# Reordering of the matmuls inside the shared weight-chunk product routine on the tensor engine

A Trainium2 kernel in raw Bass, reviewed for correctness before it was run.

## The reference

~~~python
import math
import functools
import jax
import jax.numpy as jnp
from jax import lax
import numpy as np
D_MODEL = 2048
BATCH = 1
SEQ = 256
DEPTH = 1
DEC_BATCH = 8
DEC_SEQ = 8
PAST_LEN = 256
PAGE_SIZE = 128
HEAD_DIM = 128
N_HEADS = D_MODEL // HEAD_DIM
N_ATT_HEADS = N_HEADS // 2
N_GDN_HEADS = N_HEADS - N_ATT_HEADS
W_ATT = N_ATT_HEADS * HEAD_DIM
W_GDN = N_GDN_HEADS * HEAD_DIM
D_IN = 3 * W_ATT + 4 * W_GDN + 2 * N_GDN_HEADS
MOBA_BLOCK = 256
MOBA_TOP_K = 3
Q_CHUNK = 16
GDN_CONV = 4
GDN_CHUNK = 64
D_FF = 256 * ((8 * D_MODEL // 3 + 255) // 256)
FFN_CONV = 3
NUM_BUCKETS = 32
MAX_DISTANCE = 128
EPS = 1e-6
NEG = -1e30
kernel_name = 'hymba_gdn_moba_convffn_step'
def _rmsnorm(x, w):
    x32 = x.astype(jnp.float32)
    y = x32 * lax.rsqrt(jnp.mean(x32 * x32, axis=-1, keepdims=True) + EPS)
    return (y * w.astype(jnp.float32)).astype(x.dtype)
def _l2norm(x):
    return x * lax.rsqrt(jnp.sum(x * x, axis=-1, keepdims=True) + 1e-6)
def _causal_dwconv(u, w, prev):
    t = u.shape[1]
    ext = jnp.concatenate([prev.astype(u.dtype), u], axis=1)
    y = ext[:, 0:t] * w[0]
    for j in range(1, w.shape[0]):
        y = y + ext[:, j:j + t] * w[j]
    return y, ext[:, t:]
def _rel_bucket(dist):
    n = jnp.maximum(dist, 0)
    max_exact = NUM_BUCKETS // 2
    nf = jnp.maximum(n, 1).astype(jnp.float32)
    large = max_exact + (jnp.log(nf / max_exact) / math.log(MAX_DISTANCE / max_exact)
                         * (NUM_BUCKETS - max_exact)).astype(jnp.int32)
    large = jnp.minimum(large, NUM_BUCKETS - 1)
    return jnp.where(n < max_exact, n, large)
def _moba_core(q, q_pos, k_own, v_own, own_pos, rel_bias, sel=None):
    scale = HEAD_DIM ** -0.5
    lo = jnp.einsum('bqhd,bkhd->bqhk', q, k_own).astype(jnp.float32) * scale
    b_own = rel_bias[_rel_bucket(q_pos[:, None] - own_pos[None, :])].astype(jnp.float32)
    lo = lo + jnp.transpose(b_own, (0, 2, 1))[None]
    causal = (own_pos[None, :] <= q_pos[:, None])[None, :, None, :]
    lo = jnp.where(causal, lo, NEG)
    if sel is None:
        p = jax.nn.softmax(lo, axis=-1).astype(v_own.dtype)
        return jnp.einsum('bqhk,bkhd->bqhd', p, v_own)
    k_sel, v_sel, sel_pos, sel_ok = sel
    ls = jnp.einsum('bqhd,bqhsd->bqhs', q, k_sel).astype(jnp.float32) * scale
    hidx = jnp.arange(q.shape[2])[:, None]
    ls = ls + rel_bias[_rel_bucket(q_pos[None, :, None, None] - sel_pos), hidx].astype(jnp.float32)
    ls = jnp.where(sel_ok, ls, NEG)
    n_s = ls.shape[-1]
    p = jax.nn.softmax(jnp.concatenate([ls, lo], axis=-1), axis=-1).astype(v_own.dtype)
    return (jnp.einsum('bqhs,bqhsd->bqhd', p[..., :n_s], v_sel)
            + jnp.einsum('bqhk,bkhd->bqhd', p[..., n_s:], v_own))
def _select_blocks(q, means, cur, n_sel):
    s = jnp.einsum('bqhd,bjhd->bqhj', q.astype(jnp.float32), means)
    valid = jnp.arange(means.shape[1])[None, None, None, :] < cur[None, :, None, None]
    s = jnp.where(valid, s, NEG)
    _, idx = lax.top_k(s, n_sel)
    ok = jnp.arange(n_sel)[None, None, None, :] < cur[None, :, None, None]
    return idx, jnp.broadcast_to(ok, idx.shape)
def _moba_prompt(q, k, v, rel_bias):
    b, s, h, d = q.shape
    nb = -(-s // MOBA_BLOCK)
    pad = nb * MOBA_BLOCK - s
    kb = jnp.pad(k, ((0, 0), (0, pad), (0, 0), (0, 0))).reshape(b, nb, MOBA_BLOCK, h, d)
    vb = jnp.pad(v, ((0, 0), (0, pad), (0, 0), (0, 0))).reshape(b, nb, MOBA_BLOCK, h, d)
    n_sel = min(MOBA_TOP_K, nb - 1)
    n_chunks = s // Q_CHUNK
    qc = q.reshape(b, n_chunks, Q_CHUNK, h, d).swapaxes(0, 1)
    blk_off = jnp.arange(MOBA_BLOCK)
    bidx = jnp.arange(b)[:, None, None, None]
    hidx = jnp.arange(h)[None, None, :, None]
    if n_sel > 0:
        means = kb[:, :nb - 1].astype(jnp.float32).sum(axis=2) / MOBA_BLOCK
    def one_chunk(args):
        c, q_c = args
        q_pos = c * Q_CHUNK + jnp.arange(Q_CHUNK)
        blk = (c * Q_CHUNK) // MOBA_BLOCK
        k_own = lax.dynamic_index_in_dim(kb, blk, axis=1, keepdims=False)
        v_own = lax.dynamic_index_in_dim(vb, blk, axis=1, keepdims=False)
        own_pos = blk * MOBA_BLOCK + blk_off
        sel = None
        if n_sel > 0:
            idx, ok = _select_blocks(q_c, means, q_pos // MOBA_BLOCK, n_sel)
            k_sel = kb[bidx, idx, :, hidx].reshape(b, Q_CHUNK, h, n_sel * MOBA_BLOCK, d)
            v_sel = vb[bidx, idx, :, hidx].reshape(b, Q_CHUNK, h, n_sel * MOBA_BLOCK, d)
            sel_pos = (idx[..., None] * MOBA_BLOCK + blk_off).reshape(b, Q_CHUNK, h, -1)
            sel_ok = jnp.broadcast_to(ok[..., None], idx.shape + (MOBA_BLOCK,)).reshape(b, Q_CHUNK, h, -1)
            sel = (k_sel, v_sel, sel_pos, sel_ok)
        return _moba_core(q_c, q_pos, k_own, v_own, own_pos, rel_bias, sel)
    out = lax.map(one_chunk, (jnp.arange(n_chunks), qc))
    return out.swapaxes(0, 1).reshape(b, s, h, d)
def _moba_sample(q, k_new, v_new, cache_k, cache_v, page_table, rel_bias):
    db, t, h, d = q.shape
    n_pages = page_table.shape[1]
    past = n_pages * PAGE_SIZE
    ppb = MOBA_BLOCK // PAGE_SIZE
    cur = past // MOBA_BLOCK
    q_pos = past + jnp.arange(t)
    first_own_page = cur * ppb
    n_own_past = n_pages - first_own_page
    if n_own_past > 0:
        pt = page_table[:, first_own_page:]
        k_own = jnp.concatenate([cache_k[pt].reshape(db, n_own_past * PAGE_SIZE, h, d), k_new], axis=1)
        v_own = jnp.concatenate([cache_v[pt].reshape(db, n_own_past * PAGE_SIZE, h, d), v_new], axis=1)
    else:
        k_own, v_own = k_new, v_new
    own_pos = cur * MOBA_BLOCK + jnp.arange(k_own.shape[1])
    n_sel = min(MOBA_TOP_K, cur)
    if n_sel == 0:
        return _moba_core(q, q_pos, k_own, v_own, own_pos, rel_bias)
    page_sums = lax.map(lambda j: cache_k[page_table[:, j]].astype(jnp.float32).sum(axis=1),
                        jnp.arange(cur * ppb))
    means = page_sums.swapaxes(0, 1).reshape(db, cur, ppb, h, d).sum(axis=2) / MOBA_BLOCK
    idx, ok = _select_blocks(q, means, q_pos // MOBA_BLOCK, n_sel)
    pidx = jnp.arange(db)[:, None, None, None, None]
    hidx = jnp.arange(h)[None, None, :, None, None]
    page_off = jnp.arange(ppb)
    row_off = jnp.arange(PAGE_SIZE)
    def one_tok(args):
        q_t, idx_t, ok_t, pos_t = args
        q_t, idx_t, ok_t = q_t[:, None], idx_t[:, None], ok_t[:, None]
        logical = idx_t[..., None] * ppb + page_off
        phys = page_table[pidx, logical]
        k_sel = cache_k[phys, :, hidx].reshape(db, 1, h, n_sel * MOBA_BLOCK, d)
        v_sel = cache_v[phys, :, hidx].reshape(db, 1, h, n_sel * MOBA_BLOCK, d)
        sel_pos = (logical[..., None] * PAGE_SIZE + row_off).reshape(db, 1, h, -1)
        sel_ok = jnp.broadcast_to(ok_t[..., None, None], logical.shape + (PAGE_SIZE,)).reshape(db, 1, h, -1)
        o = _moba_core(q_t, pos_t[None], k_own, v_own, own_pos, rel_bias, (k_sel, v_sel, sel_pos, sel_ok))
        return o[:, 0]
    out = lax.map(one_tok, (q.swapaxes(0, 1), idx.swapaxes(0, 1), ok.swapaxes(0, 1), q_pos))
    return out.swapaxes(0, 1)
def _gated_delta_chunked(q, k, v, g, beta, s0, chunk):
    b, t, h, _ = q.shape
    dv = v.shape[-1]
    n = t // chunk
    def blocks(x):
        x = x.reshape((b, n, chunk, h) + x.shape[3:])
        return jnp.moveaxis(x, (1, 3), (0, 2))
    incl = jnp.tri(chunk, dtype=bool)
    strict = jnp.tri(chunk, k=-1, dtype=bool)
    eye = jnp.eye(chunk, dtype=jnp.float32)
    def step(s, xs):
        qc, kc, vc, gc, bc = xs
        cg = jnp.cumsum(gc, axis=-1)
        decay = jnp.exp(jnp.where(incl, cg[..., :, None] - cg[..., None, :], -jnp.inf))
        kk = jnp.einsum('bhid,bhjd->bhij', kc, kc)
        lower = eye + jnp.where(strict, bc[..., :, None] * decay * kk, 0.0)
        eg = jnp.exp(cg)
        rhs = bc[..., None] * vc - (bc * eg)[..., None] * jnp.einsum('bhcd,bhde->bhce', kc, s)
        u = lax.linalg.triangular_solve(lower, rhs, left_side=True, lower=True, unit_diagonal=True)
        qk = jnp.einsum('bhid,bhjd->bhij', qc, kc) * decay
        o = eg[..., None] * jnp.einsum('bhcd,bhde->bhce', qc, s) + jnp.einsum('bhij,bhje->bhie', qk, u)
        g_last = cg[..., -1]
        k_dec = kc * jnp.exp(g_last[..., None] - cg)[..., None]
        s_new = jnp.exp(g_last)[..., None, None] * s + jnp.einsum('bhcd,bhce->bhde', k_dec, u)
        return s_new, o
    s, o = lax.scan(step, s0, (blocks(q), blocks(k), blocks(v), blocks(g), blocks(beta)))
    o = jnp.moveaxis(o, (0, 2), (1, 3)).reshape(b, t, h, dv)
    return o, s
def _gated_deltanet(qkv, z, a, b_logit, conv_w, conv_prev, a_log, dt_bias, norm_w, s0):
    bsz, t, _ = qkv.shape
    qkv_c, conv_new = _causal_dwconv(qkv, conv_w, conv_prev)
    qkv_c = jax.nn.silu(qkv_c.astype(jnp.float32))
    q = qkv_c[..., 0:W_GDN].reshape(bsz, t, N_GDN_HEADS, HEAD_DIM)
    k = qkv_c[..., W_GDN:2 * W_GDN].reshape(bsz, t, N_GDN_HEADS, HEAD_DIM)
    v = qkv_c[..., 2 * W_GDN:3 * W_GDN].reshape(bsz, t, N_GDN_HEADS, HEAD_DIM)
    q = _l2norm(q) * HEAD_DIM ** -0.5
    k = _l2norm(k)
    beta = jax.nn.sigmoid(b_logit.astype(jnp.float32))
    g = -jnp.exp(a_log.astype(jnp.float32)) * jax.nn.softplus(a.astype(jnp.float32) + dt_bias.astype(jnp.float32))
    chunk = GDN_CHUNK if t % GDN_CHUNK == 0 else t
    o, s = _gated_delta_chunked(q, k, v, g, beta, s0.astype(jnp.float32), chunk)
    zg = jax.nn.silu(z.astype(jnp.float32)).reshape(bsz, t, N_GDN_HEADS, HEAD_DIM)
    o = o * lax.rsqrt(jnp.mean(o * o, axis=-1, keepdims=True) + EPS) * norm_w.astype(jnp.float32) * zg
    return o.reshape(bsz, t, W_GDN).astype(qkv.dtype), s.astype(s0.dtype), conv_new
def _conv_ffn(h, w_up, conv_w, conv_b, w_down, prev):
    u = h @ w_up
    u, new_prev = _causal_dwconv(u, conv_w, prev)
    gate, val = jnp.split(u + conv_b, 2, axis=-1)
    return (jax.nn.silu(gate) * val) @ w_down, new_prev
def _layer(x, gdn_s0, gdn_conv_prev, ffn_conv_prev, attend, rms_mix_w, w_in, gdn_conv_w, gdn_a_log,
           gdn_dt_bias, gdn_norm_w, w_out, rms_ffn_w, w_up, ffn_conv_w, ffn_conv_b, w_down):
    b, t, _ = x.shape
    p = _rmsnorm(x, rms_mix_w) @ w_in
    q_att = p[..., 0:W_ATT].reshape(b, t, N_ATT_HEADS, HEAD_DIM)
    k_att = p[..., W_ATT:2 * W_ATT].reshape(b, t, N_ATT_HEADS, HEAD_DIM)
    v_att = p[..., 2 * W_ATT:3 * W_ATT].reshape(b, t, N_ATT_HEADS, HEAD_DIM)
    o = 3 * W_ATT
    qkv_gdn = p[..., o:o + 3 * W_GDN]
    o += 3 * W_GDN
    z = p[..., o:o + W_GDN]
    o += W_GDN
    a = p[..., o:o + N_GDN_HEADS]
    o += N_GDN_HEADS
    b_logit = p[..., o:o + N_GDN_HEADS]
    att = attend(q_att, k_att, v_att).reshape(b, t, W_ATT)
    gdn, s_new, gconv_new = _gated_deltanet(qkv_gdn, z, a, b_logit, gdn_conv_w, gdn_conv_prev,
                                            gdn_a_log, gdn_dt_bias, gdn_norm_w, gdn_s0)
    x = x + jnp.concatenate([att, gdn], axis=-1) @ w_out
    f, fconv_new = _conv_ffn(_rmsnorm(x, rms_ffn_w), w_up, ffn_conv_w, ffn_conv_b, w_down, ffn_conv_prev)
    return x + f, k_att, v_att, s_new, gconv_new, fconv_new
def setup_inputs(seed: int = 0) -> dict:
    key = jax.random.key(seed)
    ks = jax.random.split(key, 24)
    f32 = jnp.float32
    n_pages = PAST_LEN // PAGE_SIZE
    n_pool = (5 * DEC_BATCH * n_pages + 3) // 4
    def nrm(k, shape, s):
        return jax.random.normal(k, shape, f32) * s
    page_table = jax.random.permutation(ks[4], n_pool)[:DEC_BATCH * n_pages].reshape(DEC_BATCH, n_pages).astype(jnp.int32)
    dt = jnp.exp(jax.random.uniform(ks[12], (DEPTH, N_GDN_HEADS), f32, math.log(1e-3), math.log(1e-1)))
    return {
        'x_prompt': nrm(ks[0], (BATCH, SEQ, D_MODEL), 1.0),
        'x_sample': nrm(ks[1], (DEC_BATCH, DEC_SEQ, D_MODEL), 1.0),
        'cache_k': nrm(ks[2], (DEPTH, n_pool, PAGE_SIZE, N_ATT_HEADS, HEAD_DIM), 1.0),
        'cache_v': nrm(ks[3], (DEPTH, n_pool, PAGE_SIZE, N_ATT_HEADS, HEAD_DIM), 1.0),
        'page_table': page_table,
        'state_gdn': nrm(ks[5], (DEPTH, DEC_BATCH, N_GDN_HEADS, HEAD_DIM, HEAD_DIM), 0.1),
        'state_gdn_conv': nrm(ks[6], (DEPTH, DEC_BATCH, GDN_CONV - 1, 3 * W_GDN), 1.0),
        'state_ffn_conv': nrm(ks[7], (DEPTH, DEC_BATCH, FFN_CONV - 1, 2 * D_FF), 1.0),
        'rms_mix_w': 1.0 + nrm(ks[8], (DEPTH, D_MODEL), 0.02),
        'w_in': nrm(ks[9], (DEPTH, D_MODEL, D_IN), D_MODEL ** -0.5),
        'gdn_conv_w': nrm(ks[10], (DEPTH, GDN_CONV, 3 * W_GDN), GDN_CONV ** -0.5),
        'gdn_a_log': jnp.log(jax.random.uniform(ks[11], (DEPTH, N_GDN_HEADS), f32, 1.0, 16.0)),
        'gdn_dt_bias': dt + jnp.log(-jnp.expm1(-dt)),
        'gdn_norm_w': 1.0 + nrm(ks[13], (DEPTH, HEAD_DIM), 0.02),
        'w_out': nrm(ks[14], (DEPTH, D_MODEL, D_MODEL), D_MODEL ** -0.5),
        'rms_ffn_w': 1.0 + nrm(ks[15], (DEPTH, D_MODEL), 0.02),
        'w_up': nrm(ks[16], (DEPTH, D_MODEL, 2 * D_FF), D_MODEL ** -0.5),
        'ffn_conv_w': nrm(ks[17], (DEPTH, FFN_CONV, 2 * D_FF), FFN_CONV ** -0.5),
        'ffn_conv_b': nrm(ks[18], (DEPTH, 2 * D_FF), 0.02),
        'w_down': nrm(ks[19], (DEPTH, D_FF, D_MODEL), D_FF ** -0.5),
        'rel_bias': nrm(ks[20], (NUM_BUCKETS, N_ATT_HEADS), 0.5),
        'final_norm_w': 1.0 + nrm(ks[21], (D_MODEL,), 0.02),
    }
def reference(x_prompt, x_sample, cache_k, cache_v, page_table, state_gdn, state_gdn_conv, state_ffn_conv,
              rms_mix_w, w_in, gdn_conv_w, gdn_a_log, gdn_dt_bias, gdn_norm_w, w_out, rms_ffn_w, w_up,
              ffn_conv_w, ffn_conv_b, w_down, rel_bias, final_norm_w):
    b = x_prompt.shape[0]
    dt = x_prompt.dtype
    xp, xs = x_prompt, x_sample
    kp_l, vp_l, sp_l, gcp_l, fcp_l = [], [], [], [], []
    ks_l, vs_l, ss_l, gcs_l, fcs_l = [], [], [], [], []
    attend_p = functools.partial(_moba_prompt, rel_bias=rel_bias)
    for l in range(DEPTH):
        wl = (rms_mix_w[l], w_in[l], gdn_conv_w[l], gdn_a_log[l], gdn_dt_bias[l], gdn_norm_w[l], w_out[l],
              rms_ffn_w[l], w_up[l], ffn_conv_w[l], ffn_conv_b[l], w_down[l])
        xp, kp, vp, sp, gcp, fcp = _layer(
            xp, jnp.zeros((b, N_GDN_HEADS, HEAD_DIM, HEAD_DIM), dt),
            jnp.zeros((b, GDN_CONV - 1, 3 * W_GDN), dt), jnp.zeros((b, FFN_CONV - 1, 2 * D_FF), dt),
            attend_p, *wl)
        attend_s = functools.partial(_moba_sample, cache_k=cache_k[l], cache_v=cache_v[l],
                                     page_table=page_table, rel_bias=rel_bias)
        xs, ks_, vs_, ss, gcs, fcs = _layer(xs, state_gdn[l], state_gdn_conv[l], state_ffn_conv[l], attend_s, *wl)
        kp_l.append(kp); vp_l.append(vp); sp_l.append(sp); gcp_l.append(gcp); fcp_l.append(fcp)
        ks_l.append(ks_); vs_l.append(vs_); ss_l.append(ss); gcs_l.append(gcs); fcs_l.append(fcs)
    y_prompt = _rmsnorm(xp, final_norm_w)
    y_sample = _rmsnorm(xs, final_norm_w)
    return (y_prompt, y_sample,
            jnp.stack(kp_l), jnp.stack(vp_l), jnp.stack(sp_l), jnp.stack(gcp_l), jnp.stack(fcp_l),
            jnp.stack(ks_l), jnp.stack(vs_l), jnp.stack(ss_l), jnp.stack(gcs_l), jnp.stack(fcs_l))
_drawn_inputs = setup_inputs
def setup_inputs(seed=0):
    import zlib
    import numpy as np
    out = dict(_drawn_inputs(seed))
    spreads = {}
    factors = {'gdn_norm_w': 6.364, 'rms_ffn_w': 2.745, 'ffn_conv_b': 4.121, 'final_norm_w': 2.765}
    for name, (base, spread) in spreads.items():
        noise = np.random.default_rng([zlib.crc32(name.encode()), seed]).standard_normal(out[name].shape)
        drawn = base * np.exp(spread * noise) if base else spread * noise
        out[name] = jnp.asarray(drawn.astype(out[name].dtype))
    for name, factor in factors.items():
        out[name] = (out[name] * factor).astype(out[name].dtype)
    return out
~~~

## The kernel before

This version passed the check below.

Parts that the change does not touch are left out, as marked.

~~~python
import math
import numpy as np
import concourse.bass as bass
from concourse import mybir
F32 = mybir.dt.float32
F32R = mybir.dt.float32r
I32 = mybir.dt.int32
ACT = mybir.ActivationFunctionType
ALU = mybir.AluOpType
AX = mybir.AxisListType
P = 128
DM = 2048
KT = DM // P
SEQ, DB, DT = 256, 8, 8
NS = DB * DT
TOK = SEQ + NS
NH = 8
W = NH * P
DIN = 7 * W + 2 * NH
DFF = 5632
FT = DFF // P
NBK = 32
NEG = -1e30
EPS = 1e-6
SCALE = P ** -0.5
CQ = 4
CC = 256
RING = 4
BLK = 32
LEVELS = [1, 2, 4, 8, 16]
CONST_COLS = {}
def constants():
# ... lines 33 to 58 left out
    nf = np.maximum(n, 1).astype(np.float32)
    half = NBK // 2
    large = half + (np.log(nf / np.float32(half)) / np.float32(math.log(128 / half)) * half).astype(np.int32)
    bucket = np.where(n < half, n, np.minimum(large, NBK - 1))
    parts["bucket"] = np.concatenate([bucket[None, :] == np.arange(NBK)[:, None], np.zeros((P - NBK, 3 * P))], 0)
    at = 0
# ... lines 65 to 68 left out
CONSTS = constants()
PHASES = [("g0", 8, 4), ("g1", 8, 4), ("a0", 6, 4), ("a1", 6, 4), ("wg", 8, 2),
          ("wa0", 8, 1), ("wa1", 8, 1)]
OUT_ROWS = {"wg": 2, "wa0": 0, "wa1": 1}
LAST_PAIRS = (0, 1, 4, 5, 6, 7, 2, 3)
UP_ROWS = (0, 2, 3, 1)
# ... lines 75 to 83 left out
CHUNKS = chunk_list()
NC1 = len(CHUNKS)
FIRST = {}
# ... lines 87 to 89 left out
PER = {name: per for name, _, per in PHASES}
PAIRS = [(n, p) for n, ps, _ in PHASES for p in range(ps)]
def pair_index(name, p):
    return PAIRS.index((name, p))
KINDS_A = (1, 2, 0)
# ... lines 95 to 109 left out
ROOT_AT = 6
LATE = {0: 3, 1: 1}
# ... lines 112 to 117 left out
STATE_HEADS = (1, 2, 3, 0)
STATE_SLOTS = (1, 2, 0, 1)
# ... lines 120 to 184 left out
def att_steps(g):
# ... lines 186 to 199 left out
    for q in range(2):
        for b in range(4 * q, 4 * q + 4):
# ... lines 202 to 213 left out
            s = [x for x in s if x]
            if ("P", "PV", g, 0) in s and ("G", "pv", g, 4) not in s:
                s += [("G", "pv", g, 4 + j) for j in range(4)]
    s += [("V", "SS", g, 1), ("A", "SE", g, 1), ("V", "SN", g, 1), ("P", "PT", g, 1), ("A", "PT", g, 1), ("P", "PV", g, 1),
# ... lines 218 to 224 left out
LENGTH = {
# ... lines 226 to 234 left out
AHEAD = {"P": 0, "A": -1, "V": -1, "G": -4}
PACE = {"P": 0.85, "A": 1, "V": 1, "G": 1}
SPREAD = {"delta": 1.4, "attention": 1.25}
PARTS = 4
LO_LATER = 8
EARLY_A = ("hk", "hb", "pk", "pv", "kv")
# ... lines 241 to 247 left out
def schedule():
    slots = {(c, r): [] for c in range(-1, NC1) for r in range(PARTS)}
    slots[-1, 0] = setup_steps()
    slots[0, 2] += quarter_turns(2)
# ... lines 252 to 274 left out
    for c in range(NC1):
        for r in range(PARTS):
            at += 40 / PARTS
            while i < len(chain):
                x, first = chain[i]
                if first > c or ready > at:
                    break
                slots[c, r].append(x)
# ... lines 283 to 288 left out
                while i < len(chain) and chain[i][0][0] != "P" and chain[i][1] <= c:
# ... lines 290 to 292 left out
                    i += 1
            for until, last in ((FIRST["a0"] + 3, ("G", "so", 0, 3)), (FIRST["a1"] + 3, ("G", "so", 1, 3)),
                                (FIRST["wa1"] - 1, chain[-1][0])):
                end = order.index(last) + 1
                if (c, r) == (until, 0 if until < FIRST["wg"] else PARTS - 1) and i < end:
                    slots[c, r] += order[i:end]
                    i = end
                    ready = at
    for g in range(2):
        slots[FIRST["wg"] - 5 + 2 * g, PARTS - 1] += [("A", "mg", g), ("V", "mg", g)]
    slots[FIRST["wa0"] + 1, 0].append(("A", "fload"))
    slots[FIRST["wa1"] - 1, PARTS - 1] += [("A", "ma", 1), ("V", "ma", 1), ("G", "fz")]
    steps = ffn_param_steps()
    for n in range(5):
        slots[FIRST["wa1"] + 1 + n, 0] += steps[2 * n:2 * n + 2]
    return slots
SLOTS = schedule()
TRANSFERS = {"rbcopy", "si", "s2", "so", "gs", "hk", "kv", "pk", "pv"}
# ... lines 311 to 319 left out
TALLY = tallies()
NGA = 28
NB = FT // 4
NLOOP = (NB - 1) // 2
NROWS = 3
# ... lines 325 to 332 left out
def down_start(blk):
    return blk * 24 + (NC1 + 16 + 16) if not (isinstance(blk, int) and blk == NB - 1) else NC1 + 16 + 24 * (NB - 1)
def heads(ap, n):
    return ap[:, 0:4 * n].rearrange("p (h n) -> p h n", h=4)
def build(nc, I, O):
# ... lines 338 to 348 left out
    sp_ = Span(base)
    raw = sp_.put("w_raw", [P, RING, CQ, CC])
    whi = sp_.put("w_hi", [P, RING, CQ, CC], F32R)
    wlo = sp_.put("w_lo", [P, RING, CQ, CC], F32R)
    xres = sp_.put("x_res", [P, KT, TOK])
    yo_at = sp_.at
# ... lines 355 to 384 left out
    S = m.put("state", [P, 4, P])
# ... lines 386 to 450 left out
    rb_dram = nc.dram_tensor("rb_scratch", (NH, 3 * P), F32, kind="Internal").ap()
    rb_copies = nc.dram_tensor("rb_copies", (NH, P, 3 * P), F32, kind="Internal").ap()
    psA = nc.alloc_psum_tensor("ps_proj", [P, 4, 512], F32)
    psB = nc.alloc_psum_tensor("ps_small", [P, 4, 512], F32)
    b0, b1, b2, b3 = (psB[:, i, :] for i in range(4))
    def C(name, n=P, m_=None):
        at, width = CONST_COLS[name]
        return cst[0:n, at:at + (width if m_ is None else m_)]
    cols = {}
    at = 0
# ... lines 461 to 465 left out
    assert at <= 704
    def sm(name, n=P, lo=0, hi=None):
        a0, width = cols[name]
        return small[0:n, a0 + lo:a0 + (width if hi is None else hi)]
    def diagonal(ap):
        return ap.rearrange("p (j x) -> p j x", j=4)[:, :, 0:P].rearrange("p j (h t) -> p j h t", h=4)[:, :, :, 0:DT]
# ... lines 472 to 484 left out
    def sem(name):
        sems[name] = nc.alloc_semaphore(name)
# ... lines 487 to 505 left out
    f = {k: sem("ffn_" + k) for k in ("evac", "pad", "conv", "silu", "h", "hhi", "hlo", "add", "tap")}
    fin = {k: sem("fin_" + k) for k in ("sq", "sqs", "ss", "ms", "mt", "mr", "r", "w", "t", "ev", "half", "x7", "y0", "y1", "out", "nt", "ne", "no")}
    links = {"V": 0, "A": 0, "G": 0}
    def link(e, E, ins):
# ... lines 510 to 512 left out
    def after(e, *key):
        e.wait_ge(done[key[0]], TALLY[key])
    def of_sample(name, u, lo, hi):
        return small[NS:2 * NS, cols[name][0] + lo:cols[name][0] + hi] if u == 2 else sm(name, unit(u)[0], lo, hi)
    def out_rows(u):
        return slice(NS, 2 * NS) if u == 2 else slice(0, P)
# ... lines 519 to 532 left out
    def of_unit(name, n, u):
        return sm(name, n, 4 * u, 4 * u + 4)
    def state(slot):
        return ssm2[:, :, :] if slot == 2 else ssm[:, slot]
    def sample_heads(g, kind, j):
        return reg[g][:, 4 * kind:4 * kind + 4, SEQ + 32 * j:SEQ + 32 * j + 32].rearrange("p h (r t) -> p h r t", r=4)
# ... lines 539 to 543 left out
    def chunk_source(c):
        name, p, q, per = CHUNKS[c]
        if name[0] == "w":
            k0 = (q + OUT_ROWS[name]) * CQ
            col = out_pair(name, p) * CC
            return w_out[k0 * P:(k0 + CQ) * P, col:col + CC].rearrange("(k p) n -> p k n", p=P)
        kind, _ = tile_of(name, p, 0)
        g = int(name[1])
        col = (3 * W if name[0] == "g" else 0) + kind * W + g * 512 + (p % 2) * CC
        return w_in[q * CQ * P:(q + 1) * CQ * P, col:col + CC].rearrange("(k p) n -> p k n", p=P)
    block = nc.Block()
    with block:
        @block.sync
        def _(sp):
            def load(slot, src, use):
                sp.dma_start(raw[:, slot], src).then_inc(raw_in[slot], 16)
            prompt = I["x_prompt"][0].rearrange("(t p) d -> p t d", p=P)
            sample = I["x_sample"].rearrange("b t d -> (b t) d")
# ... lines 562 to 580 left out
            def up_source(i, q):
                pp_, kind, kq = q // 8, (q // 4) % 2, UP_ROWS[q % 4]
                rows = w_up[kq * CQ * P:(kq + 1) * CQ * P, :].rearrange("(k p) n -> p k n", p=P)
                return rows[:, :, bass.DynSlice(i * 512 + kind * DFF + pp_ * CC, CC)]
            def down_source(i, d):
# ... lines 586 to 594 left out
            for it in range(NLOOP):
                for t in range(48):
                    half, q = t // 24, t % 24
                    stream(it * 48 + (c + t), None)
                    i = it * 2 + half
                    load(t % RING, up_source(i + 1, q) if q < 16 else down_source(i, q - 16), None)
            c += 48 * NLOOP
# ... lines 602 to 616 left out
        def _(act):
            def finish(ins):
                ins.then_inc(done["A"], 1)
            def hi_part(c, slot, use):
                act.wait_ge(raw_in[slot], use * 16 + 16)
                if not isinstance(c, int) or c >= RING:
                    act.wait_ge(mm_done, c - RING + 1)
                act.activation(whi[:, slot], raw[:, slot], ACT.Copy).then_inc(hi_done, 1)
            def silu_z(n):
                name, p = PAIRS[n]
# ... lines 627 to 657 left out
            def step(x):
# ... lines 659 to 677 left out
                elif name == "xh":
                    i, q = k
                    if i == 0:
                        after(act, "V", *(("xr", 1, q) if q else ("rows",)))
                        after(act, "A", "xr", 2, q)
                    for kk_ in (4 * q + 2 * i, 4 * q + 2 * i + 1):
                        ins = act.activation(xhi[:, kk_, :], xres[:, kk_, :], ACT.Copy, scale=pT[:, 96 + kk_:97 + kk_])
                    finish(ins)
                elif name == "xr":
# ... lines 687 to 822 left out
            def square2(p):
                act.wait_ge(add_done, 16 + p + 1)
                if p >= 2:
                    act.wait_ge(sqs2, p - 1)
                k0 = 2 * out_pair("wa1", p)
                act.activation(sqb[:, p % 2], xres[:, k0:k0 + 2, :], ACT.Square).then_inc(sq2, 1)
            def weighed_hi(p):
                k0 = 2 * out_pair("wa1", p)
                if p >= 6:
                    act.wait_ge(mm_done, NC1)
                for kk_ in (k0, k0 + 1):
                    ins = act.activation(xhi[:, kk_, :], xres[:, kk_, :], ACT.Copy, scale=pT[:, 112 + kk_:113 + kk_])
                ins.then_inc(xn_h, 1)
            act.dma_start(prow[0:96, 0, :], I["gdn_conv_w"][0].rearrange("m (f c) -> (m f) c", c=P)).then_inc(prow_in, 16)
# ... lines 837 to 850 left out
            for c in range(NC1):
                if c:
                    hi_part(c + 3, (c + 3) % RING, (c + 3) // RING)
                for n, (name, p) in enumerate(PAIRS[:NGA]):
                    if c - 1 == end_chunk(n) and name[0] == "g" and p >= 6:
                        silu_z(n)
                    if c - 3 == end_chunk(n) and name[0] == "g" and p < 6:
                        silu(n)
                for r in range(PARTS):
                    for x in SLOTS[c, r]:
                        if x[0] == "A":
                            step(x)
                    for n, (name, p) in enumerate(PAIRS[:NGA]):
                        if name[0] == "g" and p < 6 and (c - end_chunk(n) - 1, r) == (0, 1):
                            first_tap(n)
                if wa_pair(c - 1) is not None:
                    square2(wa_pair(c - 1))
                    if wa_pair(c - 1) < 6:
# ... lines 869 to 893 left out
            for it in range(NLOOP):
                for t in range(48):
                    half, q = t // 24, t % 24
                    hi_part(it * 48 + (c + t + 3), (t + 3) % RING, it * 12 + (c + t + 3) // RING)
                    if it == 0 and t < 4:
                        for q_ in (16 + 2 * t, 17 + 2 * t):
                            f_events(0, q_, 0)
                    f_events(it * 2 + (1 + half), q, (1 + half) % 2)
            c += 48 * NLOOP
            def new_rows_out(r):
# ... lines 904 to 950 left out
        def _(dve):
# ... lines 952 to 955 left out
            def tt(out, a_, b_, op):
                return dve.tensor_tensor(out, a_, b_, op)
            def lo_part(c, slot):
                dve.wait_ge(hi_done, c + 1)
                dve.tensor_tensor(wlo[:, slot], raw[:, slot], whi[:, slot].bitcast(F32), ALU.subtract).then_inc(lo_done, 1)
            def evac(n):
                name, p = PAIRS[n]
# ... lines 963 to 1003 left out
            def add_pair(m_):
# ... lines 1005 to 1007 left out
                bank = 2 * (n % 2)
                k0 = 2 * out_pair(name, p)
                x = xres[:, k0:k0 + 2, :]
                tt(x, psA[:, bank:bank + 2, 0:TOK], x, ALU.add).then_inc(add_done, 1)
            def weighed_lo(p):
                k0 = 2 * out_pair("wa1", p)
                dve.wait_ge(xn_h, p + 1)
                for kk_ in (k0, k0 + 1):
                    ins = dve.scalar_tensor_tensor(out=xlo[:, kk_, :], in0=xres[:, kk_, :], scalar=pT[:, 112 + kk_:113 + kk_],
                                                   in1=xhi[:, kk_, :].bitcast(F32), op0=ALU.mult, op1=ALU.subtract)
                ins.then_inc(xn_l, 1)
            def blocks_turn(out, in_, n):
                return dve.transpose(out[0:n].rearrange("p h c -> p (h c)"), in_[0:n].rearrange("p h c -> p (h c)"))
            def step(x):
# ... lines 1022 to 1055 left out
                elif name == "xl":
                    i, q = k
                    after(dve, "A", "xh", i, q)
                    for kk_ in (4 * q + 2 * i, 4 * q + 2 * i + 1):
                        ins = dve.scalar_tensor_tensor(out=xlo[:, kk_, :], in0=xres[:, kk_, :], scalar=pT[:, 96 + kk_:97 + kk_],
                                                       in1=xhi[:, kk_, :].bitcast(F32), op0=ALU.mult, op1=ALU.subtract)
                    finish(ins)
                elif name == "wab":
# ... lines 1064 to 1121 left out
                elif name == "gt":
# ... lines 1123 to 1126 left out
                    upto = over_heads(C("upto" if u < 2 else "upto8", n, n), 4)
                    hi, lo = gates(u)
                    tt(hi[0:n, :, 0:n], upto, over_free(per_head("ghi", n, u, g), n), ALU.mult)
                    finish(tt(lo[0:n, :, 0:n], upto, over_free(per_head("glo", n, u, g), n), ALU.mult))
                elif name == "dm":
                    g, u = k
# ... lines 1133 to 1331 left out
            for c in range(NC1):
# ... lines 1333 to 1339 left out
                for n, (name, p) in enumerate(PAIRS):
                    if n < NGA and c - 1 == end_chunk(n):
                        evac(n)
                for r in range(PARTS):
                    for x in SLOTS[c, r]:
                        if x[0] == "V":
                            step(x)
                    for n, (name, p) in enumerate(PAIRS[:NGA]):
                        tap = PARTS * (c - end_chunk(n) - 1) + r
                        if name[0] == "g" and p < 6 and tap % 2 == 1 and 1 < tap < 8:
                            conv(n, tap // 2)
                if wa_pair(c - 2) is not None:
                    weighed_lo(wa_pair(c - 2))
            lo_part(NC1 + 2, (NC1 + 2) % RING)
# ... lines 1354 to 1362 left out
            def f_evac(blk, r):
                n, kind = blk * 4 + r, r % 2
                dve.wait_ge(mm_done, block_start(blk) + 4 * r + 4)
                if not isinstance(n, int) or n >= 2:
                    dve.wait_ge(f["conv"], n - 1)
                two = psA[:, 2 * kind:2 * kind + 2, 0:TOK]
# ... lines 1369 to 1374 left out
            def f_conv(blk, r, part):
# ... lines 1376 to 1378 left out
                if part != 1:
# ... lines 1380 to 1382 left out
                    dve.tensor_scalar(fnewT[:, ft:ft + 2, 2:18].rearrange("p f (b r) -> p f b r", b=DB),
                                      fue[:, kind, :, 2 + SEQ:338].rearrange("p j (b s) -> p j b s", b=DB)[:, :, :, 8:10],
                                      1.0, None, ALU.mult)
                tiles = (0, 1) if part is None else (part,)
                for tap in (2, 1, 0):
                    for j in tiles:
# ... lines 1389 to 1399 left out
            def f_hidden(blk, r):
                wv = blk * 2 + r // 2
                dve.wait_ge(f["silu"], wv + 1)
                dve.wait_ge(f["conv"], blk * 4 + r + 1)
                if not isinstance(wv, int) or wv >= 2:
                    dve.wait_ge(f["hhi"], wv - 1)
                tt(hf[:, r // 2, :, 0:SEQ], facc[:, 0, :, 0:SEQ], facc[:, 1, :, 0:SEQ], ALU.mult)
# ... lines 1407 to 1441 left out
            for it in range(NLOOP):
                for t in range(48):
                    half, q = t // 24, t % 24
                    blk = it * 2 + (1 + half)
                    if q >= 17:
                        f_add(blk - 1, q - 17)
                    lo_part(it * 48 + (c + t + 3), (t + 3) % RING)
                    if it == 0 and t < 4:
                        for q_ in (16 + 2 * t, 17 + 2 * t):
                            f_events(0, q_, 0)
                    f_events(blk, q, (1 + half) % 2)
                    if t in (23, 47):
                        f_add(blk - 1, 7)
            c += 48 * NLOOP
            def weigh(p):
                dve.wait_ge(f["add"], 8 * (NB - 1) + p + 3)
                if p >= 4:
                    dve.wait_ge(fin["t"], 3 * ((p - 4) // 2 + 1))
                for j in range(2):
                    kk_ = 2 * p + j
                    ins = dve.tensor_scalar(xn[:, p // 2 % 2, 2 * (p % 2) + j, :], xres[:, kk_, :],
                                            pT[:, 128 + kk_:129 + kk_], None, ALU.mult)
                ins.then_inc(fin["w"], 1)
            def weigh_tile(kk_):
                return dve.tensor_scalar(xn[:, kk_ // 4 % 2, kk_ % 4, :], xres[:, kk_, :], pT[:, 128 + kk_:129 + kk_], None, ALU.mult)
            dve.memset(sm("tmp", P, 0, 1), 1.0 / DM).then_inc(fin["mt"], 1)
            for d in range(8):
                if d:
                    f_add(NB - 1, d - 1)
                if d + 3 < 8:
                    lo_part(c + d + 3, (d + 3) % RING)
                if d:
                    weigh(d - 1)
            for j in range(2):
                if j:
                    dve.wait_ge(mm_done, down_start(NB - 1) + 8)
                else:
                    dve.wait_ge(fin["half"], 1)
                tt(xres[:, 14 + j, :], psB[:, 2 + j, 0:TOK], xres[:, 14 + j, :], ALU.add).then_inc(fin["x7"], 1)
                dve.wait_ge(fin["x7"], j + 1)
                ins = weigh_tile(14 + j)
            ins.then_inc(fin["w"], 1)
            dve.wait_ge(fin["ss"], 1)
            for t in range(3):
                ins = dve.tensor_scalar(sm("ssx", P, t, t + 1), token_sum(t), 1.0, EPS, ALU.mult, ALU.add)
            ins.then_inc(fin["ms"], 1)
            dve.wait_ge(fin["mr"], 1)
            dve.reciprocal(sm("rsx"), sm("ssx")).then_inc(fin["r"], 1)
            dve.wait_ge(fin["r"], 1)
            dve.wait_ge(fin["ev"], 9)
            def scale(rows, t, at_, src=None):
                out = yo[rows, t, at_]
                return dve.tensor_scalar(out, out if src is None else src, small[rows, cols["rsx"][0] + t:cols["rsx"][0] + t + 1], None, ALU.mult)
            every, low, high = slice(0, P), slice(0, NS), slice(NS, P)
            scale(every, 0, slice(0, 1024)).then_inc(fin["y0"], 1)
            scale(every, 0, slice(1024, 1536))
            dve.wait_ge(fin["t"], 10)
            scale(every, 0, slice(1536, 2048), psA[:, 0, :]).then_inc(fin["y0"], 1)
            scale(low, 2, slice(0, 1024)).then_inc(fin["y0"], 1)
            scale(high, 2, slice(0, 512))
            dve.wait_ge(fin["t"], 12)
            scale(high, 2, slice(512, 1024), psA[high, 2, :]).then_inc(fin["y0"], 1)
        @block.tensor
        def _(pe):
            def finish(ins):
                ins.then_inc(done["P"], 1)
            def products(c, slot, out_bank, k0, first, last, rhs_hi, rhs_lo, between=lambda r: None, first_tile=None):
                pe.wait_ge(lo_done, c + 1)
                for j in range(2):
                    o = out_bank[:, j, 0:TOK]
                    for kk_ in range(CQ):
                        hi = whi[:, slot, kk_, j * P:(j + 1) * P]
                        lo = wlo[:, slot, kk_, j * P:(j + 1) * P]
                        pe.matmul(o, hi, rhs_hi[:, k0 + kk_, :], start=first and kk_ == 0, stop=False)
                        pe.matmul(o, hi, rhs_lo[:, k0 + kk_, :], start=False, stop=False)
                        ins = pe.matmul(o, lo, rhs_hi[:, k0 + kk_, :], start=False, stop=last and kk_ == CQ - 1)
                        done_ = CQ * j + kk_ + 1
                        if done_ % (2 * CQ // PARTS) == 0 and done_ < 2 * CQ:
                            between(done_ * PARTS // (2 * CQ) - 1)
                    if j == 0 and first_tile is not None:
                        ins.then_inc(first_tile, 1)
                ins.then_inc(mm_done, 1)
                between(PARTS - 1)
            def project(c):
                name, p, q, per = CHUNKS[c]
                n = pair_index(name, p)
                if q == 0:
                    if n >= 2:
                        if n - 2 < NGA:
                            pe.wait_ge(evac_done, n - 1)
                        else:
                            pe.wait_ge(add_done, n - 1 - NGA)
                    elif n == 1:
                        after(pe, "V", "xl", 1, 3)
                    if name in ("wa0", "wa1") and p == 0:
                        after(pe, "V", "ma", int(name[2]))
                if n == 0:
                    after(pe, "V", "xl", 1, q)
                if name == "wg" and p == 0:
                    after(pe, "V", "mg", q)
                k0 = (q + OUT_ROWS.get(name, 0)) * CQ
                bank = 2 * (n % 2)
                hi_, lo_ = xhi, xlo
                if name == "wg":
                    k0, hi_, lo_ = q * CQ, zhi, zlo
                products(c, c % RING, psA[:, bank:bank + 2, :], k0, q == 0, q == per - 1, hi_, lo_, lambda r: quarter(c, r))
            def quarter(c, r):
                for x in SLOTS[c, r]:
                    if x[0] == "P":
                        step(x)
            def turn(out, in_, n):
                return pe.transpose(out, in_, C("ident", n, n))
            def sum_squares():
                pe.wait_ge(sqs2, 7)
                pe.matmul(b3[:, 0:TOK], C("ones"), rs2[:, :], start=True, stop=False)
                pe.wait_ge(sq2, 8)
                for j in range(2):
                    ins = pe.matmul(b3[:, 0:TOK], C("ones"), sqb[:, 1, j, :], start=False, stop=j == 1)
                ins.then_inc(ssq2, 1)
            def step(x):
                name, k = x[1], x[2:]
                if name == "rows":
                    pe.wait_ge(ident_in, 16)
                    pe.wait_ge(prow_in, 16 * 5)
                    turn(psA[:, 0, 0:P], prow[:, 0, :], P)
                    finish(turn(psA[:, 0, P:P + 17], prow[0:17, 1, :], 17))
                elif name == "prev":
                    pe.wait_ge(prev_in, 16 * 2)
                    after(pe, "A", "xr", 2, 3)
                    for r in range(4):
                        turn(b1[:, r * P:(r + 1) * P], prow[:, 2 + r, :], P)
                    finish(turn(b2[:, 0:64], prow[0:64, 6, :], 64))
                elif name == "rb":
                    pe.wait_ge(consts_in, 16)
                    pe.wait_ge(rows_in, 16 * NROWS)
                    finish(pe.matmul(b3[0:NH, 0:3 * P], sm("rb", NBK), C("bucket", NBK), start=True, stop=True))
                elif name == "xt":
                    t, q = k
                    n, _ = unit(t)
                    pe.wait_ge(x_in[q], 32)
                    if q >= 2:
                        after(pe, "V" if t == 1 else "A", "xr", t, q - 2)
                    for j in range(4):
                        ins = turn(turned(t, q)[:, j * n:(j + 1) * n], xraw[0:n, t, (4 * q + j) * P:(4 * q + j + 1) * P], n)
                    finish(ins)
                elif name == "root":
# ... lines 1588 to 1592 left out
                elif name == "ab":
                    after(pe, "V", "wab")
                    after(pe, "V", "root")
                    for kk_ in range(KT):
                        at = 32 * (kk_ % 4)
                        ins = pe.matmul(b0[at:at + 32, 0:TOK], wabs[:, kk_, :], xres[:, kk_, :], start=kk_ < 4, stop=kk_ >= KT - 4,
                                        skip_group_check=True)
                    finish(ins)
# ... lines 1601 to 1642 left out
                elif name == "cg":
# ... lines 1644 to 1652 left out
                    ones = ones_r[0:n, :]
                    hi, lo = gates(u)
                    pe.matmul(heads(b3, n), ones, hi[0:n, :, 0:n], start=True, stop=False)
                    finish(pe.matmul(heads(b3, n), ones, lo[0:n, :, 0:n], start=False, stop=True))
                elif name == "kk":
                    g, u = k
# ... lines 1659 to 1768 left out
                elif name == "sh":
                    g, h = k
                    slot = (0, 1, 2, 0)[h]
                    pe.wait_ge(s_in[slot], 16 * (2 * g + 1, 2 * g + 1, g + 1, 2 * g + 2)[h])
                    if h == 0:
                        after(pe, "G", "zm", g)
                        after(pe, "V", "oz", g, 1)
                    for r in range(4):
                        for part, kind in ((0, 8), (NS, 0)):
                            for j in range(2):
                                b = 4 * j + r
                                ins = pe.matmul(b3[part + 32 * j:part + 32 * j + 32, h * P:(h + 1) * P],
                                                reg[g][:, kind + h, 32 * b:32 * b + 32], state(slot)[:, b, :],
                                                start=h == 0 and r == 0, stop=h == 3 and r == 3, skip_group_check=True)
                    finish(ins)
# ... lines 1784 to 1827 left out
                elif name == "O":
                    g, h = k
                    after(pe, "A", "T", g, h)
                    if h:
                        after(pe, "A", "O", g, h - 1)
                    pe.matmul(b3[:, 0:SEQ], vt[:, 0, h, :], pt[:, h % 2, 0:SEQ], start=True, stop=False)
                    finish(pe.matmul(b3[:, P:SEQ], vt[:, 1, h, :], pt[:, h % 2, SEQ:SEQ + P], start=False, stop=True))
                elif name == "hb":
                    g = k[0]
# ... lines 1837 to 1878 left out
                elif name == "PV":
                    g, q = k
                    after(pe, "A", "PT", g, q)
                    for j in range(4):
                        pe.wait_ge(pv_in[j], 32 * (2 * g + q + 1))
                        for i in range(2):
                            for h in range(4):
                                at = P * j + 32 * h
                                pe.matmul(b3[32 * h:32 * h + 32, 384:512], pz[:, i, at:at + 32], vp[:, j, i, h, :],
                                          start=j == 0 and i == 0, stop=False, skip_group_check=True)
                    for h in range(4):
                        ins = pe.matmul(b3[32 * h:32 * h + 32, 384:512], po[0:NS, 32 * h:32 * h + 32], vt[0:NS, 2, h, :],
                                        start=False, stop=True, skip_group_check=True)
                    finish(ins)
                elif name == "OT":
# ... lines 1894 to 1910 left out
            def up(c, blk, q):
                pair, turn_ = q // 4, q % 4
                n = blk * 4 + pair
                if turn_ == 0 and (not isinstance(n, int) or n >= 2):
                    pe.wait_ge(f["evac"], n - 1)
                if isinstance(c, int) and c < NC1 + 4:
# ... lines 1917 to 1919 left out
                bank = 2 * (pair % 2)
                products(c, q % RING, psA[:, bank:bank + 2, :], UP_ROWS[turn_] * CQ, turn_ == 0, turn_ == 3, xhi, xlo)
            def down(c, blk, d, par, first_tile=None):
                n = blk * 8 + d
                pe.wait_ge(f["add"], n + 1)
                if d == 0:
                    pe.wait_ge(f["hlo"], blk * 2 + 2)
                bank = 2 * (d % 2)
                products(c, d % RING, psB[:, bank:bank + 2, :], 0, True, True, hhi[:, par], hlo[:, par], first_tile=first_tile)
            c = NC1
            for q in range(16):
# ... lines 1931 to 1934 left out
            for it in range(NLOOP):
                for t in range(48):
                    half, q = t // 24, t % 24
                    blk = it * 2 + (1 + half)
                    cc = it * 48 + (c + t)
                    if q < 16:
                        up(cc, blk, q)
                    else:
                        down(cc, it * 2 + half, q - 16, half)
            c += 48 * NLOOP
            def new_rows_turn(r):
# ... lines 1946 to 1951 left out
            def last_sums():
                pe.wait_ge(fin["mt"], 1)
                pe.wait_ge(fin["ne"], 5)
                pe.wait_ge(f["add"], NB * 8 + 1)
                def add(x, first, last):
                    for t, rows in ((0, slice(0, P)), (1, slice(0, P)), (2, slice(0, NS)), (2, slice(NS, P))):
                        n, c0 = unit(t)
                        ins = pe.matmul(token_sum(t)[rows, :], x[:, c0:c0 + n], sm("tmp", P, 0, 1), start=first, stop=last)
                    return ins
                pe.wait_ge(fin["sq"], 8)
                add(sqb[:, 1, 0, :], True, False)
                pe.wait_ge(fin["sqs"], 7)
                add(rs2, False, False)
                pe.wait_ge(fin["sq"], 9)
                add(sqb[:, 1, 1, :], False, True).then_inc(fin["ss"], 1)
            def turn_y(q):
                pe.wait_ge(fin["w"], 2 * q + 2)
# ... lines 1969 to 1978 left out
            for d in range(8):
                down(c + d, NB - 1, d, (NB - 1) % 2, fin["half"] if d == 7 else None)
                if d == 0:
                    pe.wait_ge(f["conv"], 4 * NB)
# ... lines 1983 to 1993 left out
        def _(pool):
# ... lines 1995 to 2024 left out
            def step(x):
# ... lines 2026 to 2066 left out
                elif name in ("si", "s2"):
                    g, h = k if name == "si" else (k[0], 0)
                    slot = (0, 1, 2, 0)[h] if name == "si" else 1
                    if name == "s2":
                        pool.wait_ge(s_out[1], 16 * (2 * g + 1))
# ... lines 2072 to 2080 left out
                    if h == 2 and g:
                        pool.wait_ge(s_out[2], 16)
                    pool.dma_start(state(slot), I["state_gdn"][0, :, 4 * g + h].rearrange("b d e -> d b e"))\
                        .then_inc(s_in[slot], 16)
                elif name == "so":
                    g, h = k
# ... lines 2087 to 2089 left out
                    else:
                        after(pool, "V", "us", g, h)
                        slot = STATE_SLOTS[h]
                        pool.dma_start(O["ss"][0, :, 4 * g + STATE_HEADS[h]].rearrange("b d e -> d b e"), state(slot))\
                            .then_inc(s_out[slot], 16)
                elif name == "gs":
                    after(pool, "A", "gs")
# ... lines 2097 to 2128 left out
                elif name in ("pk", "pv"):
# ... lines 2130 to 2133 left out
                    if name == "pk":
                        slot = b % 2
                        if b > 1 or g:
                            after(pool, "P", "kt", *((g, b - 2) if b > 1 else (0, DB - 2 + b)))
                        cache, tile_, arrived = I["cache_k"], kp, pk_in
                    else:
                        slot = b % 4
                        if b > 3 or g:
                            after(pool, "P", "PV", *((g, 0) if b > 3 else (0, 1)))
# ... lines 2143 to 2152 left out
                    for i in range(2):
                        src = cache[0].rearrange("n s h d -> n s (h d)")[bass.DynSlice(page[i], 1), :, 512 * g:512 * g + 512]
                        pool.dma_start(tile_[:, slot, i].rearrange("p h d -> p (h d)"), src.rearrange("a s c -> (a s) c"))\
                            .then_inc(arrived[slot], 16)
                elif name == "qz":
                    g = k[0]
# ... lines 2159 to 2189 left out
            for c in range(NC1):
# ... lines 2191 to 2194 left out
                for n, (name, p) in enumerate(PAIRS[:NGA]):
# ... lines 2196 to 2198 left out
                    if c - 3 == end_chunk(n) and name[0] == "g":
                        nxt = {5: n + 3}.get(p, n + 1)
                        if p < 5 or (p == 5 and name == "g0"):
                            pads(nxt)
                for x in (x for r in range(PARTS) for x in SLOTS[c, r]):
                    if x[0] == "G":
                        step(x)
                if wa_pair(c - 1) is not None:
                    square_sum(wa_pair(c - 1), sq2, sqs2)
            def f_pads(blk, r, par):
                n = blk * 4 + r
                kind = r % 2
                if n == 0:
                    after(pool, "A", "fp", 4)
                if not isinstance(n, int) or n >= 2:
                    pool.wait_ge(f["conv"], n - 1)
                for j in range(2):
# ... lines 2216 to 2226 left out
            for it in range(NLOOP):
                for t in range(48):
                    half, q = t // 24, t % 24
                    f_events(it * 2 + (1 + half), q, (1 + half) % 2)
            for r in range(5):
                pool.wait_ge(fin["ne"], r + 1)
# ... lines 2233 to 2245 left out
_INS = ["x_prompt", "x_sample", "cache_k", "cache_v", "page_table", "state_gdn", "state_gdn_conv", "state_ffn_conv",
        "rms_mix_w", "w_in", "gdn_conv_w", "gdn_a_log", "gdn_dt_bias", "gdn_norm_w", "w_out", "rms_ffn_w", "w_up",
        "ffn_conv_w", "ffn_conv_b", "w_down", "rel_bias", "final_norm_w"]
_OUTS = [("yp", (1, SEQ, DM)), ("ys", (DB, DT, DM)), ("kp", (1, 1, SEQ, NH, P)), ("vp", (1, 1, SEQ, NH, P)),
# ... lines 2250 to 2252 left out
def kernel(**inputs):
    import concourse.bacc as bacc
    from concourse.bass_utils import run_bass_kernel_spmd
    nc = bacc.Bacc("TRN2", target_bir_lowering=False, num_devices=1)
    arrays = {f"in_{n}_dram": np.ascontiguousarray(inputs[n]) for n in _INS}
    arrays["in_consts_dram"] = CONSTS
    I = {n[3:-5]: nc.dram_tensor(n, a.shape, mybir.dt.from_np(a.dtype), kind="ExternalInput").ap() for n, a in arrays.items()}
    O = {n: nc.dram_tensor(f"out_{n}_dram", s, F32, kind="ExternalOutput").ap() for n, s in _OUTS}
# ... lines 2261 to 2264 left out
~~~

## The change

The product routine handles one 512-row by 256-column weight chunk as two output tiles, each built from three split-precision products per contraction tile. The new version makes the contraction tile the outer loop and alternates between the two output banks. Consecutive matmuls then accumulate into different PSUM banks, and the same moving operand is used for both tiles back to back. The interleaved schedule steps, the chunk-completion semaphore and the early signal for the first tile of the last down-projection chunk keep their meaning.

~~~diff
--- before.py
+++ after.py
@@ -1506,21 +1506,24 @@
             def finish(ins):
                 ins.then_inc(done["P"], 1)
             def products(c, slot, out_bank, k0, first, last, rhs_hi, rhs_lo, between=lambda r: None, first_tile=None):
                 pe.wait_ge(lo_done, c + 1)
-                for j in range(2):
-                    o = out_bank[:, j, 0:TOK]
-                    for kk_ in range(CQ):
-                        hi = whi[:, slot, kk_, j * P:(j + 1) * P]
-                        lo = wlo[:, slot, kk_, j * P:(j + 1) * P]
-                        pe.matmul(o, hi, rhs_hi[:, k0 + kk_, :], start=first and kk_ == 0, stop=False)
-                        pe.matmul(o, hi, rhs_lo[:, k0 + kk_, :], start=False, stop=False)
-                        ins = pe.matmul(o, lo, rhs_hi[:, k0 + kk_, :], start=False, stop=last and kk_ == CQ - 1)
-                        done_ = CQ * j + kk_ + 1
-                        if done_ % (2 * CQ // PARTS) == 0 and done_ < 2 * CQ:
-                            between(done_ * PARTS // (2 * CQ) - 1)
-                    if j == 0 and first_tile is not None:
-                        ins.then_inc(first_tile, 1)
+                for kk_ in range(CQ):
+                    start, stop = first and kk_ == 0, last and kk_ == CQ - 1
+                    o = [out_bank[:, j, 0:TOK] for j in range(2)]
+                    hi = [whi[:, slot, kk_, j * P:(j + 1) * P] for j in range(2)]
+                    lo = [wlo[:, slot, kk_, j * P:(j + 1) * P] for j in range(2)]
+                    x_hi, x_lo = rhs_hi[:, k0 + kk_, :], rhs_lo[:, k0 + kk_, :]
+                    pe.matmul(o[0], hi[0], x_hi, start=start, stop=False)
+                    pe.matmul(o[1], hi[1], x_hi, start=start, stop=False)
+                    pe.matmul(o[0], hi[0], x_lo, start=False, stop=False)
+                    pe.matmul(o[1], hi[1], x_lo, start=False, stop=False)
+                    half = pe.matmul(o[0], lo[0], x_hi, start=False, stop=stop)
+                    ins = pe.matmul(o[1], lo[1], x_hi, start=False, stop=stop)
+                    if kk_ < CQ - 1:
+                        between(kk_)
+                if first_tile is not None:
+                    half.then_inc(first_tile, 1)
                 ins.then_inc(mm_done, 1)
                 between(PARTS - 1)
             def project(c):
                 name, p, q, per = CHUNKS[c]
~~~

## The check

The check is the build for the chip, then a run in the instruction-level simulator with its race detector on. The run must end, and the outputs must be finite and agree with the reference within bounds. The ways it can end:

A. it passes
B. a data race: two accesses to the same memory (SBUF, PSUM or DRAM) that nothing orders, a PSUM bank conflict among them
C. a semaphore race: a wait that different increments can meet, or an increment or clear that is not ordered with a wait and can change what the wait sees
D. deadlock or hang: instructions wait on each other for ever, whether the build finds the cycle, the simulator stops, or the run times out
E. NaN or inf turns up in an output or on the way
F. wrong values: finite, but they differ from the reference by more than the check allows
G. a read of memory that was never written or still holds another tile's data, or an access out of bounds
H. the build refuses the kernel: no space, an operand or instruction that the hardware rules do not allow, or a check of the builder such as low-precision accumulation
I. the chip stops the program with an error

## The review, before the run

**Accumulation flags and banks.** `o[0]` and `o[1]` are `out_bank[:, 0, 0:TOK]` and `out_bank[:, 1, 0:TOK]`. They belong to `psA` or `psB`, each `[P, 4, 512]` F32, so each output sits in its own 2 KiB bank.
- The Trainium skill's PSUM page says a starting matmul clears written-bits only in the bank holding its output, over the quadrants it writes. The start on `o[1]` therefore cannot disturb `o[0]`.
- Each bank gets one start (`first and kk_ == 0`, on its first hi·x_hi) and one stop (`last and kk_ == CQ - 1`, on its last lo·x_hi).
- Two groups open at once is not new. For `per` = 4 the old code already left bank 0 open while it worked on bank 1.

**Numerics.** Within each bank the sequence per `kk_` is still hi·x_hi, hi·x_lo, lo·x_hi, with `kk_` ascending. The order of the fp32 additions in a bank does not change.

**Earlier first write of the second bank.** This is the one real change in hazard. The second bank used to be started after 12 matmuls and two `between` calls; now it is started by the second matmul.
- In `up` and `down`, `between` does nothing, so no wait stood between the two banks. `pe.wait_ge(f["evac"], n - 1)` and `pe.wait_ge(f["add"], n + 1)` already had to cover both.
- In `project`, `add_done` comes from a single `tt` over `psA[:, bank:bank+2, 0:TOK]`. `evac_done` is waited on once per pair, before either bank.
- Pair 0 takes banks 0 and 1. The `rows` transposes use bank 0, and `xl` through `xh` waits for `rows`.
- Pair 1 takes banks 2 and 3 and waits for `xl 1 3`.
- A step in quarter 0 or 1 of a chunk with q = 0 that wrote the pair's second bank would now be harmful. The visible steps (`ab`, `cg`, `sh`, `O`, `PV`) write `psB`. `quarter_turns(2)` sits in quarter 2 of chunk 0, where bank 1 was already open before.

**Placement of scheduled steps.** The old condition fired at `done_` = 2, 4, 6, after 6, 12 and 18 matmuls. The new `between(kk_)` fires for `kk_` = 0, 1, 2, after the same 6, 12 and 18. `between(3)` still follows the `mm_done` increment. The PE step order that `TALLY` counts is unchanged, so no new wait cycle arises.

**`mm_done`.** There is one increment per chunk, on the last of 24 matmuls. Matmuls complete in program order, so it covers both banks and all reads of `whi`, `wlo` and the moving operand. `hi_part` still waits for `c - RING + 1` before it overwrites the ring slot. No visible consumer relies on one half of a chunk's columns finishing early, apart from `fin["half"]`.

**`fin["half"]`.** It is passed only for `d == 7` of the last block, so it increments once.
- `half` is the last matmul into `o[0]`, which is `psB` bank 2, at `kk_` = 3.
- The vector engine waits for `fin["half"]` at 1 and reads `psB[:, 2]`. Only `ins`, into bank 3, can still be running, and that is another bank.
- Bank 3 is read after `mm_done` reaches `down_start(NB - 1) + 8`.
- `half.then_inc` is attached after `ins` has been emitted. It names the returned instruction, and each of the two instructions carries one update.
- The signal comes later than before. The PE does not need that vector work to finish chunk 7, so nothing blocks.

**Operands.** `hi` and `lo` use the same slices as before, `j * P:(j + 1) * P` for j = 0 and 1. `x_hi` and `x_lo` use `k0 + kk_`. Every chunk still reads the same four contraction tiles, so the overwrites of `xhi` by `weighed_hi` keep their order. Nothing unwritten is read, and dtypes and sizes do not change.

**Least trust.** The left-out body of `evac`, together with `silu_z`, deserves the least trust: it must release both banks of a pair before `evac_done`. The old second-bank write relied on the same pair-level wait, apart from incidental waits inside steps.

Chances: A 94%, B 2%, C 0.5%, D 1%, E 0.5%, F 1%, G 0.3%, H 0.5%, I 0.2%.

Forecast: A.

## The result

The version passed the check. It also gave the right result on a Trainium2 chip.

## Why

The change reorders 24 matmuls per chunk and moves one signal. Four places carried the risk.

**Sums in each bank.** `o[0]` and `o[1]` lie in different banks of a `[P, 4, 512]` F32 tensor, so each `start` acts on its own bank. The Trainium skill's PSUM page says that a starting matmul clears the written-bits of its whole bank over the quadrants it writes. Had both groups shared a bank, the second start would have cleared the first group's bits, and its next product would have overwritten instead of added. At 320 columns each the two outputs would not fit one bank in any case.

Each bank still receives hi·x_hi, hi·x_lo, lo·x_hi with `kk_` rising, so the order of additions is the old one. A slip with only `o[0]` given `start=start` would have left the second bank to add onto what its last user left there (not run).

**The earlier write to the second bank.** It was the 13th matmul of a chunk and is now the 2nd. No wait for the second bank alone stood in between in `products`. In `up` and `down` the callback `between` does nothing, so `pe.wait_ge(f["evac"], n - 1)` and `pe.wait_ge(f["add"], n + 1)` already covered both banks.

For `down` the count can be worked out. `weigh(p)` waits for `8 * (NB - 1) + p + 3`, which puts the add of index n at value n + 3. For n of 2 or more, the wait for n + 1 therefore asks for the add of n − 2, the last user of the same two banks.

In `project`, in a chunk with q = 0, the quarters 0 and 1 used to run before the second bank was opened. A step there that used that bank, or whose wait happened to protect it, would now be exposed. The PE steps that are printed with an explicit bank, apart from the set-up step `rows`, write `psB`, while projections write `psA`. The bodies of `evac` and `turned` and the full slot list are not printed; for them the passing run with the race detector is the evidence.

**The schedule steps.** The old code called `between` for 0, 1, 2 after 6, 12 and 18 matmuls, and so does the new one. `if kk_ < CQ - 1` keeps `between(PARTS - 1)` to a single call, after `mm_done`. Without that guard the quarter 3 steps would be emitted twice and `done["P"]` would no longer match `TALLY` (not run). The new call is right only because `CQ` and `PARTS` are both 4; the old formula converted between them.

**The two signals.** `ins` is the last of the 24 matmuls and carries `mm_done`. Matmuls finish in program order, so the increment covers both banks and the weight slot. Had `mm_done` gone on `half`, the last product into `o[1]` could still be running when a reader or a slot overwrite was released (not run).

`fin["half"]` is raised once, for `d == 7`, whose banks are 2 and 3 of `psB`. `half` at `kk_` = 3 is that chunk's last write to bank 2, and the vector engine then reads `psB[:, 2 + j, 0:TOK]` for j = 0. Of that chunk at most one matmul, into bank 3, may still be in flight. The chunk's result in bank 3 is read only after `dve.wait_ge(mm_done, down_start(NB - 1) + 8)`.

The signal used to fire after 12 matmuls and now fires after 23, so most of its head start is gone. It cannot cause a cycle: inside that chunk the PE waits for nothing the vector engine does after it.

The evidence does not settle whether the reordering is faster, nor whether the outputs match the old version bit for bit.

## On a chip

The chip run gave the right result, so little is left open here. A simulator pass alone would leave real engine timing open. Nothing shown measures the speed of the new order on the chip.

## The review in hindsight

The forecast was right. The deciding step was to treat the "Earlier first write of the second bank" as the one new hazard and then ask, caller by caller, which wait had covered that bank before. Together with the per-bank sequence ("hi·x_hi, hi·x_lo, lo·x_hi, with `kk_` ascending") it covers, as far as the printed code allows, two ways in which values could have changed.

The count of 6, 12 and 18 matmuls closed the schedule question, and placing `half` in bank 2 with `ins` in bank 3 closed the moved signal.

One small gap: the review counted the `between` calls without saying that `between(kk_)` matches the old formula only because `CQ` equals `PARTS`. It also took the offset in `f["add"]` on trust, although the wait in `weigh` gives it. Neither affects the result.

## What to carry to other kernels

When matmuls of two accumulation groups are interleaved, check that the groups sit in different PSUM banks or different 32-partition quadrants, each with its own start and stop (or, on disjoint columns of one bank and quadrant, that only the first matmul issued there has the start and only the last one the stop), and that the order of products within each bank is kept. Then find the first write to each bank in the old and the new order, and name the wait that covers the bank that is now touched earlier. For each signal, check that it rides on the last matmul into the region its reader uses or on a later one, and recount callbacks that emit scheduled work.
